# A change to a kernel

A Trainium2 kernel in Tile for eight cores. Each change is traced through the code before it is run; then its result is given, and at the end why.

## The inputs

From the reference program:

~~~python
D_MODEL = 1024
BATCH = 1
SEQ = 1024
DEPTH = 2
N_HEADS = D_MODEL // 128
QK_NOPE_DIM = 64
QK_ROPE_DIM = 32
QK_HEAD_DIM = QK_NOPE_DIM + QK_ROPE_DIM
V_HEAD_DIM = 64
ATTN_WIDTH = N_HEADS * V_HEAD_DIM
Q_LORA_RANK = D_MODEL // 4
KV_LORA_RANK = D_MODEL // 4
ROPE_THETA = 10000.0
Q_BLOCK = 128
FOURIER_WIDTH = D_MODEL // 2
FOURIER_GROUP_DIM = 128
N_FOURIER_GROUPS = FOURIER_WIDTH // FOURIER_GROUP_DIM
N_BRANCHES = 2
NORM_EPS = 1e-6
IN_WIDTH = (Q_LORA_RANK + KV_LORA_RANK + QK_ROPE_DIM + ATTN_WIDTH
            + 2 * FOURIER_WIDTH + N_BRANCHES * D_MODEL)
kernel_name = "hybrid_mla_fourier_gated_encoder"
_drawn_inputs = setup_float32
def setup_float32(seed: int = 0) -> dict:
    key = jax.random.key(0)
    ks = jax.random.split(key, 14)
    L, D = DEPTH, D_MODEL
    def nrm(k, shape, fan_in):
        return jax.random.normal(k, shape, jnp.float32) * fan_in ** -0.5
    def gain(k, shape):
        return 1.0 + 0.05 * jax.random.normal(k, shape, jnp.float32)
    return {
        "x": jax.random.normal(ks[0], (BATCH, SEQ, D), jnp.float32),
        "norm_g": gain(ks[1], (L, D)),
        "w_in": nrm(ks[2], (L, D, IN_WIDTH), D),
        "q_latent_g": gain(ks[3], (L, Q_LORA_RANK)),
        "kv_latent_g": gain(ks[4], (L, KV_LORA_RANK)),
        "w_uq": nrm(ks[5], (L, Q_LORA_RANK, N_HEADS * QK_HEAD_DIM), Q_LORA_RANK),
        "w_ukv": nrm(ks[6], (L, KV_LORA_RANK, N_HEADS * (QK_NOPE_DIM + V_HEAD_DIM)), KV_LORA_RANK),
        "q_head_g": gain(ks[7], (L, QK_HEAD_DIM)),
        "k_head_g": gain(ks[8], (L, QK_HEAD_DIM)),
        "w_attn_proj": nrm(ks[9], (L, ATTN_WIDTH, D), ATTN_WIDTH),
        "w_fourier_proj": nrm(ks[10], (L, FOURIER_WIDTH, D), FOURIER_WIDTH),
        "b_merge": 0.1 * jax.random.normal(ks[11], (L, N_BRANCHES, D), jnp.float32),
        "w_out": nrm(ks[12], (L, D, D), D) * (2 * DEPTH) ** -0.5,
    }
def setup_float32(seed=0):
    import zlib
    import numpy as np
    out = dict(_drawn_inputs(seed))
    spreads = {}
    factors = {'norm_g': 4.523,
     'q_latent_g': 8.0,
     'kv_latent_g': 8.0,
     'w_uq': 3.629,
     'w_ukv': 3.277,
     'q_head_g': 8.0,
     'k_head_g': 8.0,
     'w_attn_proj': 3.274,
     'b_merge': 8.0}
    for name, (base, spread) in spreads.items():
        noise = np.random.default_rng([zlib.crc32(name.encode()), seed]).standard_normal(out[name].shape)
        drawn = base * np.exp(spread * noise) if base else spread * noise
        out[name] = __import__('jax').numpy.asarray(drawn.astype(out[name].dtype))
    for name, factor in factors.items():
        out[name] = (out[name] * factor).astype(out[name].dtype)
    return out
def setup_inputs():
    return {k: jnp.asarray(v).astype(jnp.bfloat16) for k, v in setup_float32(0).items()}
~~~

## The kernel

This version passes the check below.

~~~python
from collections import deque
import numpy as np
from concourse import mybir
import concourse.bass as bass
BF = mybir.dt.bfloat16
F32 = mybir.dt.float32
F16 = mybir.dt.float16
FR = mybir.dt.float32r
AF = mybir.ActivationFunctionType
OP = mybir.AluOpType
AX = mybir.AxisListType
GROUPS = [list(range(8))]
EPS = 1e-6
QK_SCALE = 96.0 ** -0.5
def input_shard_spec():
    return {}
def _tables():
    n = np.arange(128)
    t1 = np.zeros((128, 8, 16, 2))
    for r in range(8):
        k2 = r + 8 * np.arange(16)
        a = 2 * np.pi * np.outer(n, k2) / 128
        t1[:, r, :, 0] = np.cos(a)
        t1[:, r, :, 1] = -np.sin(a)
    t1 = t1.reshape(128, 256) / np.sqrt(128)
    a = 2 * np.pi * np.outer(n, n) / 128
    c, s = np.cos(a) / np.sqrt(128), np.sin(a) / np.sqrt(128)
    t2 = np.concatenate([c, -s, s, c], axis=1)
    tw = np.zeros((8, 128, 2, 128))
    for pid in range(8):
        for j1 in range(8):
            for q in range(16):
                k = pid + 8 * q + 128 * np.arange(8)
                th = 2 * np.pi * j1 * k / 1024
                cols = q + 16 * np.arange(8)
                tw[pid, j1 * 16 + q, 0, cols] = np.cos(th)
                tw[pid, j1 * 16 + q, 1, cols] = np.sin(th)
    tw *= 0.5 / np.sqrt(8)
    inv = 10000.0 ** (-np.arange(16) / 16.0)
    cs = np.zeros((8, 128, 64))
    for pid in range(8):
        ang = ((8 * n + pid)[:, None] * inv[None]).astype(np.float64)
        cs[pid] = np.concatenate([np.cos(ang), np.cos(ang), np.sin(ang), np.sin(ang)], axis=1)
    eye = np.eye(128)
    t16 = np.concatenate([t1, t2], axis=1).astype(np.float16)
    e32 = eye.astype(np.float32)
    ctw = np.concatenate([cs.astype(np.float32), tw.reshape(8, 128, 256).astype(np.float16).view(np.float32)], axis=2)
    return t16, ctw, e32
def kernel(tc, ins, outs):
    nc = tc.nc
    T16, CTW, E32 = _tables()
    t16_d = nc.inline_tensor(T16, name="t16_c")
    ctw_d = nc.inline_tensor(CTW, name="ctw_c")
    e32_d = nc.inline_tensor(E32, name="e32_c")
    pid = nc.sync.partition_id()
    ACT, DVE, POOL, PE = nc.scalar, nc.vector, nc.gpsimd, nc.tensor
    with (
        tc.sbuf_pool(name="const", bufs=1) as cst,
        tc.sbuf_pool(name="wgt", bufs=2) as wp,
        tc.sbuf_pool(name="wg", bufs=8) as wgp,
        tc.sbuf_pool(name="act", bufs=1) as sb,
        tc.sbuf_pool(name="pt", bufs=4) as ptp,
        tc.psum_pool(name="ps", bufs=1) as pp,
    ):
        def psW(name, shape=(128, 512), dt=F32):
            return pp.tile(list(shape), dt, name=name, tag="W", bufs=2)
        def psS(name, shape=(128, 512), dt=F32):
            return pp.tile(list(shape), dt, name=name, tag="S", bufs=2)
        def psT(name, shape=(128, 512), dt=F32):
            return pp.tile(list(shape), dt, name=name, tag="T", bufs=2)
        def psO(name, shape=(128, 512), dt=F32):
            return pp.tile(list(shape), dt, name=name, tag="O", bufs=1)
        def psM(name, shape=(128, 512), dt=F32):
            return pp.tile(list(shape), dt, name=name, tag="M", bufs=1)
        ACT.preload_act_table_set("natural_log_exp_and_others")
        xrow = cst.tile([128, 1024], BF, name="xrow")
        x_own = ins["x"][0].rearrange("(r e) d -> e r d", e=8)[bass.ds(pid, 1)].rearrange("o r d -> (o r) d")
        for h in range(2):
            nc.sync.dma_start(out=xrow[:, 512 * h:512 * h + 512], in_=x_own[:, 512 * h:512 * h + 512])
        e32 = cst.tile([128, 128], F32, name="e32")
        ACT.dma_start(out=e32[:], in_=e32_d[:, :])
        vec = cst.tile([48, 128], BF, name="vec")
        ACT.dma_start(out=vec[0:16, :], in_=ins["norm_g"].rearrange("l (k p) -> (l k) p", p=128))
        ACT.dma_start(out=vec[16:48, :], in_=ins["b_merge"].rearrange("l b (k p) -> (l b k) p", p=128))
        vec2 = cst.tile([4, 96], BF, name="vec2")
        POOL.dma_start(out=vec2[0:2, :], in_=ins["q_head_g"][:, :])
        POOL.dma_start(out=vec2[2:4, :], in_=ins["k_head_g"][:, :])
        vec3 = cst.tile([4, 256], BF, name="vec3")
        POOL.dma_start(out=vec3[0:2, :], in_=ins["q_latent_g"][:, :])
        POOL.dma_start(out=vec3[2:4, :], in_=ins["kv_latent_g"][:, :])
        W = [{}, {}]
        gated = {}
        def gate(key, inst):
            info = mybir.DependencyInfo(mybir.DependencyClass.Sync, mybir.DependencyReason.DATA)
            for d in gated.pop(key, []):
                tc.add_manual_dep(d.ins, inst.ins.name, info, reason="weights after the exchange")
        def load_lat(l):
            w = W[l]["lat"] = wp.tile([128, 8, 544], BF, name="w_lat")
            src = ins["w_in"][l].rearrange("(k p) c -> p k c", p=128)
            for i in range(0, 8, 2):
                nc.sync.dma_start(out=w[:, i:i + 2, :], in_=src[:, i:i + 2, 0:544])
        def load_up(l):
            w = W[l]["ukv"] = wp.tile([128, 2, 1024], BF, name="w_ukv")
            src = ins["w_ukv"][l].rearrange("(k p) c -> p k c", p=128)
            for i in range(2):
                nc.sync.dma_start(out=w[:, i, :], in_=src[:, i, :])
            w = W[l]["uq"] = wp.tile([128, 2, 768], BF, name="w_uq")
            src = ins["w_uq"][l].rearrange("(k p) c -> p k c", p=128)
            for i in range(2):
                nc.sync.dma_start(out=w[:, i, :], in_=src[:, i, :])
        items = [(l, nm) for l in range(2) for nm in ("u", "zf", "za", "g0", "g1", "g2", "fp", "g3", "ap", "o0", "o1")]
        ring = {"next": 0, "free": 8}
        COL0 = {"u": 1056, "zf": 1568, "za": 544, "g0": 3104, "g1": 3616, "g2": 2080, "g3": 2592, "o0": 0, "o1": 512}
        HELD = {(0, "g1"): 0, (0, "g2"): 0, (0, "g3"): 0, (0, "fp"): 0, (1, "ap"): 1, (1, "o0"): 1, (1, "o1"): 1}
        def load_ring(l, nm):
            held = gated.setdefault(HELD[(l, nm)], []) if (l, nm) in HELD else []
            if nm in ("fp", "ap"):
                w = wgp.tile([128, 4, 1024], BF, name="w_" + nm, tag="g")
                src = ins["w_fourier_proj" if nm == "fp" else "w_attn_proj"][l].rearrange("(k p) c -> p k c", p=128)
                for i in range(4):
                    for j in range(2):
                        held.append(nc.sync.dma_start(out=w[:, i, 512 * j:512 * j + 512], in_=src[:, i, 512 * j:512 * j + 512]))
            else:
                w = wgp.tile([128, 8, 512], BF, name="w_" + nm, tag="g")
                src = ins["w_out" if nm[0] == "o" else "w_in"][l].rearrange("(k p) c -> p k c", p=128)
                c0 = COL0[nm]
                for i in range(8):
                    held.append(nc.sync.dma_start(out=w[:, i, :], in_=src[:, i, c0:c0 + 512]))
            W[l][nm] = w
        def refill(done=0):
            ring["free"] += done
            while ring["next"] < len(items) and ring["free"] > 0:
                if items[ring["next"]] == (1, "u"):
                    load_lat(1)
                    load_up(1)
                load_ring(*items[ring["next"]])
                ring["next"] += 1
                ring["free"] -= 1
        load_lat(0)
        load_up(0)
        ctw = cst.tile([128, 192], F32, name="ctw")
        nc.sync.dma_start(out=ctw[:], in_=ctw_d[bass.ds(pid, 1)].rearrange("o r d -> (o r) d"))
        cs = ctw[:, 0:64]
        tw = ctw[:, 64:192].bitcast(F16)
        t16 = cst.tile([128, 768], F16, name="t16")
        nc.sync.dma_start(out=t16[:], in_=t16_d[:, :])
        refill()
        T1 = t16[:, 0:256]
        T2re = t16[:, 256:512]
        T2im = t16[:, 512:768]
        idb = cst.tile([128, 128], BF, name="idb")
        DVE.tensor_copy(idb[:], e32[:])
        idr = cst.tile([128, 128], FR, name="idr")
        id2r = cst.tile([128, 128], FR, name="id2r")
        negi = cst.tile([128, 128], BF, name="negi")
        onesb = cst.tile([128, 2], BF, name="onesb")
        DVE.memset(onesb[:], 1.0)
        ones16 = cst.tile([128, 128], F16, name="ones16")
        POOL.memset(ones16[:], 1.0)
        epst = cst.tile([128, 1], F32, name="epst")
        POOL.memset(epst[:], EPS)
        nmp = cst.tile([128, 8, 128], BF, name="nmp")
        POOL.memset(nmp[:], 0.0)
        va = cst.tile([128, 8, 66], F16, name="va")
        POOL.memset(va[:, :, 64:66], 2.0)
        idh = cst.tile([128, 128], F16, name="idh")
        recvK = cst.tile([128, 8, 128], FR, name="recvK")
        recvQ = [cst.tile([128, 8, 64], FR, name="recvQ%d" % h) for h in range(2)]
        recvO = [cst.tile([64, 8, 64], F16, name="recvO%d" % h) for h in range(2)]
        recvFV = cst.tile([128, 8, 16, 12], F16, name="recvFV")
        POOL.tensor_copy(recvK[96:97, :, :], ones16[96:97, :].unsqueeze(1).broadcast_to([1, 8, 128]))
        warm = cst.tile([128, 512], BF, name="warm")
        DVE.memset(warm[:], 0.0)
        wm_ps = psO("wm_ps")
        for i in range(10):
            PE.matmul(wm_ps[:, :], warm[:, 0:128], warm[:], start=True, stop=True)
        vT = cst.tile([128, 48], F32, name="vT")
        hb = cst.tile([128, 32], F32, name="hb")
        xT = sb.tile([128, 8, 128], F32, name="xT", bufs=2)
        def keep_warm():
            PE.matmul(psT("wm_ps")[:, :], warm[:, 0:128], warm[:], start=True, stop=True)
        filler = deque()
        posts = deque()
        def fill(n=1):
            for _ in range(n):
                late = list(posts)
                posts.clear()
                if filler:
                    filler.popleft()()
                for f in late:
                    f()
        tabs = []
        gl = cst.tile([128, 2, 512], BF, name="gl")
        gh = cst.tile([128, 4, 32], BF, name="gh")
        def latent_gain(l, eng):
            g_ps = psW("gl_ps")
            for i in range(2):
                PE.matmul(g_ps[:, 256 * i:256 * i + 256], idb[0:4, 2 * i + l:2 * i + l + 1].broadcast_to([4, 128]), vec3[:, :], start=True, stop=True)
            eng(gl[:, l, :], g_ps[:, :])
        def head_tables():
            h_ps = psT("h_ps", (128, 1024), BF)
            PE.transpose(h_ps[0:96, 0:4], vec2[:, :], idb[0:4, 0:4])
            hg = cst.tile([96, 4], F32, name="hg")
            DVE.tensor_copy(hg[:], h_ps[0:96, 0:4])
            gqk = cst.tile([96, 2], F32, name="gqk")
            DVE.memset(gqk[64:96, :], 1.0)
            DVE.tensor_tensor(gqk[0:64, :], hg[0:64, 0:2], hg[0:64, 2:4], op=OP.mult)
            b_ps = psT("b_ps")
            for i in range(4):
                PE.matmul(b_ps[:, 32 * i:32 * i + 32], idb[0:4, i:i + 1].broadcast_to([4, 128]), vec2[:, 64:96], start=True, stop=True)
            DVE.tensor_copy(gh[:], b_ps[:, 0:128].rearrange("p (a c) -> p a c", c=32))
            for l in range(2):
                tq = cst.tile([128, 64], F32, name="tq_%d" % l)
                tk = cst.tile([128, 64], F32, name="tk_%d" % l)
                for i in range(2):
                    POOL.tensor_tensor(tk[:, 32 * i:32 * i + 32], cs[:, 32 * i:32 * i + 32], gh[:, 2 + l, :], op=OP.mult)
                    POOL.tensor_tensor(tq[:, 32 * i:32 * i + 32], cs[:, 32 * i:32 * i + 32], gh[:, l, :], op=OP.mult)
                tabs.append((gqk, tq, tk))
        with tc.manual_schedule(engines={mybir.EngineType.PE, mybir.EngineType.Activation, mybir.EngineType.DVE}):
            for l in range(2):
                w = W[l]
                gT = vT[:, 8 * l:8 * l + 8]
                hi = sb.tile([128, 8, 128], BF, name="hi")
                lo = sb.tile([128, 8, 128], BF, name="lo")
                sq = sb.tile([128, 8, 128], BF, name="sq")
                lat = psO("lat")
                kp = psM("kp")
                st = sb.tile([128, 16], F32, name="st", bufs=2)
                dg = sb.tile([128, 128], F16, name="dg")
                ms = psW("ms")
                def ms_mm(k):
                    PE.matmul(ms[:, 0:2], sq[:, k, :], onesb[:], start=k == 0, stop=k == 7)
                def lat_kv(k):
                    for part, src in enumerate((hi, lo)):
                        PE.matmul(kp[:, 0:288], src[:, k, :], w["lat"][:, k, 256:544], start=part == 0 and k == 0, stop=part == 1 and k == 7)
                def lat_ql(k):
                    for part, src in enumerate((hi, lo)):
                        PE.matmul(lat[:, 0:256], src[:, k, :], w["lat"][:, k, 0:256], start=part == 0 and k == 0, stop=part == 1 and k == 7)
                def x_hi(k, src):
                    ACT.activation(hi[:, k, :], src[:, k, :], AF.Copy, scale=gT[:, k:k + 1])
                def x_lo(k, src):
                    DVE.scalar_tensor_tensor(lo[:, k, :], src[:, k, :], gT[:, k:k + 1], hi[:, k, :], op0=OP.mult, op1=OP.subtract)
                if l == 0:
                    vT_ps = psT("vT_ps", (128, 1024), BF)
                    PE.transpose(vT_ps[:, 0:48], vec[:, :], idb[0:48, 0:48])
                    DVE.tensor_copy(vT[:], vT_ps[:, 0:48])
                    x_ps = [psS("x_ps", (128, 4, 128), BF) for h in range(2)]
                    for k in range(8):
                        PE.transpose(x_ps[k // 4][:, k % 4, :], xrow[:, 128 * k:128 * k + 128], idb[:])
                    def x_in(k):
                        DVE.tensor_copy(xT[:, k:k + 2, :], x_ps[k // 4][:, k % 4:k % 4 + 2, :])
                    x_in(0)
                    x_in(2)
                    for k in range(8):
                        x_hi(k, xT)
                        x_lo(k, xT)
                        if k in (0, 1):
                            x_in(4 + 2 * k)
                    for h in range(2):
                        POOL.tensor_tensor(sq[:, 4 * h:4 * h + 4, :], xT[:, 4 * h:4 * h + 4, :], xT[:, 4 * h:4 * h + 4, :], op=OP.mult)
                    for k in range(4):
                        lat_kv(k)
                        lat_ql(k)
                    latent_gain(0, ACT.copy)
                    head_tables()
                    DVE.tensor_scalar_mul(hb[:], vT[:, 16:48], 0.5)
                    DVE.tensor_copy(idr[:], e32[:])
                    DVE.tensor_scalar_mul(id2r[:], e32[:], 2.0)
                    DVE.tensor_scalar_mul(negi[:], e32[:], -1.0)
                    DVE.tensor_copy(idh[:], e32[:])
                    lat_kv(4)
                    lat_ql(4)
                    for k in range(5, 7):
                        lat_kv(k)
                        ms_mm(2 * k - 10)
                        ms_mm(2 * k - 9)
                    for k in range(4, 7):
                        ms_mm(k)
                    lat_ql(5)
                else:
                    xn = sb.tile([128, 8, 128], F32, name="xT", bufs=2)
                    x_ps2s = {}
                    def out_mm(k, i0, i1):
                        if i0 == 0:
                            x_ps2s[k] = psS("x_ps2")
                        c = k % 4
                        for i in range(i0, i1):
                            PE.matmul(x_ps2s[k][:, 0:128], W[0]["o%d" % (k // 4)][:, i, 128 * c:128 * c + 128], mT[:, i, :], start=i == 0, stop=i == 7)
                    for k in range(8 + 1):
                        if k < 8:
                            c = k % 4
                            if k == 0:
                                out_mm(0, 0, 6)
                                out_mm(1, 0, 6)
                                out_mm(0, 6, 8)
                            elif k == 1:
                                out_mm(1, 6, 8)
                            else:
                                out_mm(k, 0, 8)
                            x_ps2 = x_ps2s[k]
                            if c == 3:
                                refill(1)
                            DVE.scalar_tensor_tensor(xn[:, k, :], x_ps2[:, 0:128], 0.5, xT[:, k, :], op0=OP.mult, op1=OP.add)
                            x_hi(k, xn)
                            POOL.tensor_tensor(sq[:, k, :], xn[:, k, :], xn[:, k, :], op=OP.mult)
                        if k >= 1:
                            x_lo(k - 1, xn)
                        if k >= 2:
                            lat_kv(k - 2)
                            if k < 7:
                                lat_ql(k - 2)
                    xT = xn
                    lat_ql(5)
                    for k in range(7):
                        ms_mm(k)
                    lat_ql(6)
                lat_kv(7)
                ms_mm(7)
                if l == 0:
                    lat_ql(6)
                lat_ql(7)
                gqk, tq, tk = tabs[l]
                xg = sb.tile([128, 4, 128], F32, name="xg")
                for k in range(4):
                    POOL.tensor_tensor(xg[:, k, :], xT[:, 4 + k, :], gT[:, 4 + k:5 + k].broadcast_to([128, 128]), op=OP.mult)
                rb = sb.tile([128, 128], F32, name="rb")
                cg = sb.tile([128, 512], F32, name="cg")
                chi = sb.tile([128, 512], BF, name="chi")
                clo = sb.tile([128, 512], BF, name="clo")
                scr = sb.tile([128, 768], F32, name="scr")
                KV, QL = slice(256, 512), slice(0, 256)
                cT = sb.tile([128, 8, 128], BF, name="cT")
                def c_T(c_ps, s_, j):
                    src = (chi, clo)[j]
                    for i in range(2):
                        PE.transpose(c_ps[:, 2 * j + i, :], src[:, s_.start + 128 * i:s_.start + 128 * i + 128], idb[:])
                DVE.tensor_tensor(cg[:, KV], kp[:, 0:256], gl[:, l, KV], op=OP.mult)
                ACT.activation(st[:, 0:1], ms[:, 0:1], AF.Ln, scale=1.0 / 1024, bias=epst[:])
                ACT.activation(st[:, 1:2], st[:, 0:1], AF.Exp, scale=-0.5)
                ACT.copy(chi[:, KV], cg[:, KV])
                DVE.tensor_scalar_mul(dg[:], e32[:], st[:, 1:2])
                DVE.tensor_tensor(clo[:, KV], cg[:, KV], chi[:, KV], op=OP.subtract)
                DVE.tensor_tensor(cg[:, QL], lat[:, 0:256], gl[:, l, QL], op=OP.mult)
                ACT.activation(scr[:, 256:512], lat[:, 0:256], AF.Square, accum_out=st[:, 4:5])
                ACT.copy(chi[:, QL], cg[:, QL])
                c_kv = psT("c_kv", (128, 4, 128), BF)
                keep_warm()
                c_T(c_kv, KV, 0)
                rb_ps = psW("rb_ps")
                PE.matmul(rb_ps[:, 0:128], ones16[:], dg[:], start=True, stop=True)
                c_T(c_kv, KV, 1)
                DVE.tensor_copy(cT[:, 0:4, :], c_kv[:, :, :])
                ACT.copy(rb[:], rb_ps[:, 0:128])
                keep_warm()
                DVE.tensor_tensor(clo[:, QL], cg[:, QL], chi[:, QL], op=OP.subtract)
                c_ql = psW("c_ql", (128, 4, 128), BF)
                c_T(c_ql, QL, 0)
                DVE.tensor_scalar(st[:, 2:3], ms[:, 0:1], EPS / 1024, EPS * EPS, op0=OP.mult, op1=OP.add)
                hn = sb.tile([128, 8, 128], F16, name="hn")
                for k in range(4, 8):
                    POOL.tensor_tensor(hn[:, k, :], xg[:, k - 4, :], rb[:], op=OP.mult)
                ACT.activation(scr[:, 0:256], kp[:, 0:256], AF.Square, accum_out=st[:, 3:4])
                kpe = sb.tile([128, 32], F32, name="kpe")
                ACT.activation(kpe[:], kp[:, 256:288], AF.Copy, scale=st[:, 1:2])
                ACT.activation(st[:, 5:6], st[:, 3:4], AF.Ln, scale=1.0 / 256, bias=st[:, 2:3])
                ACT.activation(st[:, 6:7], st[:, 5:6], AF.Exp, scale=-0.5)
                ACT.activation(st[:, 7:8], st[:, 5:6], AF.Exp, scale=-1.0)
                sqp = sb.tile([128, 32], F32, name="sqp")
                ACT.activation(sqp[:], kpe[:], AF.Square, accum_out=st[:, 8:9])
                ukv = w["ukv"][:].rearrange("p k (h c) -> p k h c", c=128)
                k_ps = psT("k_ps")
                for i in range(4):
                    PE.matmul(k_ps[:, :], cT[:, i, :], ukv[:, i % 2, :, 0:64], start=i == 0, stop=i == 3)
                c_T(c_ql, QL, 1)
                DVE.tensor_copy(cT[:, 4:8, :], c_ql[:, :, :])
                v_ps = psO("v_ps")
                for i in range(4):
                    PE.matmul(v_ps[:, :], cT[:, i, :], ukv[:, i % 2, :, 64:128], start=i == 0, stop=i == 3)
                q_ps = [psS("q_ps0"), psS("q_ps1")]
                for b in range(2):
                    for i in range(4):
                        PE.matmul(q_ps[b][:, 0:384], cT[:, 4 + i, :], w["uq"][:, i % 2, 384 * b:384 * b + 384], start=i == 0, stop=i == 3)
                for k in range(4):
                    DVE.scalar_tensor_tensor(hn[:, k, :], xT[:, k, :], gT[:, k:k + 1], rb[:], op0=OP.mult, op1=OP.mult)
                POOL.tensor_scalar(st[:, 9:10], st[:, 4:5], 1.0 / 256, st[:, 2:3], op0=OP.mult, op1=OP.add)
                POOL.tensor_scalar_mul(st[:, 9:10], st[:, 9:10], EPS)
                kA = sb.tile([128, 32], F32, name="kA")
                kB = sb.tile([128, 32], F32, name="kB")
                POOL.tensor_tensor(kA[:], kpe[:], tk[:, 0:32], op=OP.mult)
                POOL.tensor_tensor(kB[:], kpe[:], tk[:, 32:64], op=OP.mult)
                POOL.tensor_tensor(kA[:, 0:16], kA[:, 0:16], kB[:, 16:32], op=OP.subtract)
                POOL.tensor_tensor(kA[:, 16:32], kA[:, 16:32], kB[:, 0:16], op=OP.add)
                ssh = sb.tile([128, 48], F32, name="ssh", bufs=2)
                sqk = sb.tile([128, 512], F32, name="sqk")
                qA = sb.tile([128, 8, 32], F32, name="qA")
                qB = sb.tile([128, 8, 32], F32, name="qB")
                qp = sb.tile([128, 8, 32], F32, name="qp")
                kn = [sb.tile([128, 4, 96], FR, name="kn%d" % b) for b in range(2)]
                qn = [sb.tile([128, 4, 96], FR, name="qn%d" % b) for b in range(2)]
                rk, rq, rkk = ssh[:, 24:32], ssh[:, 32:40], ssh[:, 40:48]
                qh_ = [q_ps[b][:, 0:384].rearrange("p (h c) -> p h c", c=96) for b in range(2)]
                def q_square(b):
                    ACT.activation(scr[:, 384 * b:384 * b + 384], q_ps[b][:, 0:384], AF.Square)
                    ACT.copy(qp[:, 4 * b:4 * b + 4, :], qh_[b][:, :, 64:96])
                    DVE.reduce_sum(ssh[:, 8 + 4 * b:12 + 4 * b], scr[:, 384 * b:384 * b + 384].rearrange("p (h c) -> p h c", c=96), axis=AX.X)
                    hs = slice(4 * b, 4 * b + 4)
                    POOL.tensor_tensor(qA[:, hs, :], qp[:, hs, :], tq[:, 0:32].unsqueeze(1).broadcast_to([128, 4, 32]), op=OP.mult)
                    POOL.tensor_tensor(qB[:, hs, :], qp[:, hs, :], tq[:, 32:64].unsqueeze(1).broadcast_to([128, 4, 32]), op=OP.mult)
                    POOL.tensor_tensor(qA[:, hs, 0:16], qA[:, hs, 0:16], qB[:, hs, 16:32], op=OP.subtract)
                    POOL.tensor_tensor(qA[:, hs, 16:32], qA[:, hs, 16:32], qB[:, hs, 0:16], op=OP.add)
                def q_rs(b):
                    c = slice(4 * b, 4 * b + 4)
                    ACT.activation(ssh[:, 16 + 4 * b:20 + 4 * b], ssh[:, 8 + 4 * b:12 + 4 * b], AF.Ln, scale=1.0 / 96, bias=st[:, 9:10])
                    ACT.activation(ssh[:, 32 + 4 * b:36 + 4 * b], ssh[:, 16 + 4 * b:20 + 4 * b], AF.Exp, scale=-0.5)
                def q_norm(b):
                    hs = slice(4 * b, 4 * b + 4)
                    DVE.tensor_tensor(qn[b][:, :, 0:64], qh_[b][:, :, 0:64], rq[:, hs].unsqueeze(2).broadcast_to([128, 4, 64]), op=OP.mult)
                    DVE.tensor_tensor(qn[b][:, :, 64:96], qA[:, hs, :], rq[:, hs].unsqueeze(2).broadcast_to([128, 4, 32]), op=OP.mult)
                ACT.activation(sqk[:], k_ps[:, :], AF.Square)
                DVE.reduce_sum(ssh[:, 0:8], sqk[:].rearrange("p (h c) -> p h c", c=64), axis=AX.X)
                DVE.tensor_scalar(ssh[:, 0:8], ssh[:, 0:8], st[:, 7:8], st[:, 8:9], op0=OP.mult, op1=OP.add)
                q_square(0)
                ACT.activation(ssh[:, 16:24], ssh[:, 0:8], AF.Ln, scale=1.0 / 96, bias=epst[:])
                ACT.activation(rk, ssh[:, 16:24], AF.Exp, scale=-0.5)
                DVE.tensor_scalar_mul(rkk, rk, st[:, 6:7])
                for b in range(2):
                    hs = slice(4 * b, 4 * b + 4)
                    DVE.tensor_tensor(
                        kn[b][:, :, 0:64], k_ps[:, 256 * b:256 * b + 256].rearrange("p (h c) -> p h c", c=64),
                        rkk[:, hs].unsqueeze(2).broadcast_to([128, 4, 64]), op=OP.mult)
                    DVE.tensor_tensor(
                        kn[b][:, :, 64:96], kA[:].unsqueeze(1).broadcast_to([128, 4, 32]),
                        rk[:, hs].unsqueeze(2).broadcast_to([128, 4, 32]), op=OP.mult)
                q_square(1)
                q_rs(0)
                q_norm(0)
                q_rs(1)
                q_norm(1)
                sendFV = sb.tile([128, 8, 16, 12], F16, name="sendFV")
                sendK = sb.tile([128, 8, 128], FR, name="sendK")
                sendQ = sb.tile([128, 2, 8, 64], FR, name="sendQ")
                us = sb.tile([128, 512], F16, name="us")
                u_ps = psW("u_ps")
                def u_mm(k0, k1):
                    for k in range(k0, k1):
                        PE.matmul(u_ps[:, :], hn[:, k, :], w["u"][:, k, :], start=k == 0, stop=k == 7)
                def zf_unit(c):
                    if c == 0:
                        zf_ps.append(psM("zf_ps"))
                    for k in range(8):
                        PE.matmul(zf_ps[0][:, 128 * c:128 * c + 128], w["zf"][:, k, 128 * c:128 * c + 128], hn[:, k, :], start=k == 0, stop=k == 7)
                zf_ps = []
                def head_T(src, b):
                    t_ps = psT("t_ps", (128, 4, 128), FR)
                    for i in range(4):
                        PE.transpose(t_ps[0:96, i, :], src[b][:, i, :], idr[:])
                    return t_ps[0:96, :, :].bitcast(F32)
                def four1(b):
                    a_ps = psW("a_ps")
                    for i in range(2):
                        PE.matmul(a_ps[:, 256 * i:256 * i + 256], us[:, 128 * (2 * b + i):128 * (2 * b + i) + 128], T1, start=True, stop=True)
                    (ACT.copy if b == 0 else DVE.tensor_copy)(
                        sendFV[:, :, :, 4 * b:4 * b + 4].rearrange("p r c (j i) -> p j r c i", j=2),
                        a_ps[:, :].rearrange("p (j r c i) -> p j r c i", j=2, r=8, i=2))
                zf_unit(0)
                u_mm(0, 2)
                t_ = head_T(kn, 0)
                ACT.copy(sendK[0:96, 0:4, :], t_)
                zf_unit(1)
                t_ = head_T(kn, 1)
                DVE.tensor_copy(sendK[0:96, 4:8, :], t_)
                with tc.collective(replica_groups=GROUPS, shared_outs=[recvK[:]], sems=1, stream="k") as cc:
                    (rv,) = cc.sems
                    inc = cc.remote_dma_broadcast_einops(recvK[0:96], sendK[0:96], remote_sem=rv, rearrange="R p S f -> S p R f")
                    cc.wait_inc(rv, inc, acquire=[recvK[0:96]])
                u_mm(2, 8)
                sq_out = [sendQ[0:96, :, 4 * b:4 * b + 4, :].rearrange("p t h r -> p h t r") for b in range(2)]
                t_ = head_T(qn, 0)
                ACT.activation(sq_out[0], t_.rearrange("p h (t r) -> p h t r", t=2), AF.Copy, scale=gqk[:, l:l + 1])
                ACT.copy(us[:], u_ps[:, :])
                zf_unit(2)
                t_ = head_T(qn, 1)
                DVE.tensor_scalar_mul(sq_out[1], t_.rearrange("p h (t r) -> p h t r", t=2), gqk[:, l:l + 1])
                for h in range(2):
                    with tc.collective(replica_groups=GROUPS, shared_outs=[recvQ[h][:]], sems=1, stream="q%d" % h) as cc:
                        (rv,) = cc.sems
                        inc = cc.remote_dma_broadcast_einops(recvQ[h][0:96], sendQ[0:96, h], remote_sem=rv, rearrange="R p S f -> S p R f")
                        cc.wait_inc(rv, inc, acquire=[recvQ[h][0:96]])
                zf_unit(3)
                ACT.activation(sendFV[:, :, :, 8:12], v_ps[:, :].rearrange("p (h c i) -> p h c i", c=16, i=4), AF.Copy, scale=st[:, 6:7])
                four1(0)
                four1(1)
                with tc.collective(replica_groups=GROUPS, shared_outs=[recvFV[:]], sems=1, stream="fv") as cc:
                    (rv,) = cc.sems
                    inc = cc.remote_dma_broadcast_einops(
                        recvFV[:].rearrange("p s c i -> p s (c i)"), sendFV[:].rearrange("p s c i -> p s (c i)"),
                        remote_sem=rv, rearrange="R p S f -> S p R f")
                    cc.wait_inc(rv, inc, acquire=[recvFV[:]])
                refill(1)
                zs = {nm: sb.tile([128, 4, 128], F16, name="zs_" + nm) for nm in ("zf", "za")}
                tg = [sb.tile([128, 512], F16, name="tg%d" % j) for j in range(4)]
                mf = sb.tile([128, 2, 512], F16, name="mf")
                fz = sb.tile([128, 4, 128], F16, name="fz")
                gs = sb.tile([128, 4, 256], F16, name="gs")
                cur = {}
                def z_unit(nm, c, l=l, w=w, hn=hn, zs=zs, cur=cur):
                    if c == 0:
                        cur["z"] = psW("z_ps")
                    z_ps = cur["z"]
                    for k in range(8):
                        PE.matmul(z_ps[:, 128 * c:128 * c + 128], w[nm][:, k, 128 * c:128 * c + 128], hn[:, k, :], start=k == 0, stop=k == 7)
                    if c == 3:
                        refill(1)
                        tz = sb.tile([128, 512], F16, name="tz", bufs=2)
                        ACT.activation(tz[:], z_ps[:, :], AF.Tanh, scale=0.5)
                        posts.append(lambda: DVE.scalar_tensor_tensor(zs[nm][:].rearrange("p c r -> p (c r)"), tz[:], 1.0, z_ps[:, :], op0=OP.add, op1=OP.mult))
                def g_unit(j, c, l=l, w=w, hn=hn, tg=tg, cur=cur):
                    if c % 2 == 0:
                        cur["g"] = psW("gp")
                    gp = cur["g"]
                    for k in range(8):
                        PE.matmul(gp[:, 128 * (c % 2):128 * (c % 2) + 128], w["g%d" % j][:, k, 128 * c:128 * c + 128], hn[:, k, :], start=k == 0, stop=k == 7)
                    if c % 2 == 1:
                        for i in range(2):
                            bi = 16 * l + (8, 12, 0, 4)[j] + c - 1 + i
                            ACT.activation(tg[j][:, 128 * (c - 1 + i):128 * (c + i)], gp[:, 128 * i:128 * i + 128], AF.Tanh, scale=0.5, bias=hb[:, bi:bi + 1])
                    if c == 3:
                        refill(1)
                def f2_unit(b, gs=gs):
                    g_ps = psW("g_ps")
                    for i in range(2):
                        for ri, tab in ((0, T2re), (1, T2im)):
                            PE.matmul(g_ps[:, 256 * i:256 * i + 256], recvFV[:].rearrange("p s c i -> p (s c) i")[:, :, 2 * (2 * b + i) + ri], tab,
                                      start=ri == 0, stop=ri == 1)
                    posts.append(lambda: DVE.tensor_copy(gs[:, 2 * b:2 * b + 2, :], g_ps[:, :].rearrange("p (g c) -> p g c", g=2)))
                def f3_unit(gs=gs, fz=fz, zs=zs):
                    f_ps = psW("f_ps")
                    for g_ in range(4):
                        for ri in range(2):
                            PE.matmul(f_ps[:, 128 * g_:128 * g_ + 128], gs[:, g_, 128 * ri:128 * ri + 128], tw[:, 128 * ri:128 * ri + 128], start=ri == 0, stop=ri == 1)
                    posts.append(lambda: DVE.tensor_tensor(fz[:].rearrange("p c r -> p (c r)"), f_ps[:, :], zs["zf"][:].rearrange("p c r -> p (c r)"), op=OP.mult))
                def y_unit(j, c2, w=w, fz=fz, tg=tg, mf=mf, cur=cur):
                    if c2 == 0:
                        cur["y"] = psW("yf_ps")
                    y_ps = cur["y"]
                    for c in (2 * c2, 2 * c2 + 1):
                        for k in range(4):
                            PE.matmul(y_ps[:, 128 * c:128 * c + 128], w["fp"][:, k, 512 * j + 128 * c:512 * j + 128 * c + 128], fz[:, k, :], start=k == 0, stop=k == 3)
                    if c2 == 1:
                        if j == 1:
                            refill(1)
                        posts.append(lambda: DVE.scalar_tensor_tensor(mf[:, j, :], tg[j][:], 1.0, y_ps[:, :], op0=OP.add, op1=OP.mult))
                tz = sb.tile([128, 512], F16, name="tz", bufs=2)
                gate(l, ACT.activation(tz[:], zf_ps[0][:, :], AF.Tanh, scale=0.5))
                DVE.scalar_tensor_tensor(zs["zf"][:].rearrange("p c r -> p (c r)"), tz[:], 1.0, zf_ps[0][:, :], op0=OP.add, op1=OP.mult)
                refill(1)
                for c in range(4):
                    filler.append(lambda c=c, f=z_unit: f("za", c))
                for j in range(2):
                    for c in range(4):
                        filler.append(lambda j=j, c=c, f=g_unit: f(j, c))
                if l == 0:
                    filler.append(lambda: latent_gain(1, ACT.copy))
                for b in range(2):
                    filler.append(lambda b=b, f=f2_unit: f(b))
                for c in range(4):
                    filler.append(lambda j=2, c=c, f=g_unit: f(j, c))
                    if c == 1:
                        filler.append(f3_unit)
                for j in range(2):
                    for c2 in range(2):
                        filler.append(lambda j=j, c=c2, f=y_unit: f(j, c))
                for c in range(4):
                    filler.append(lambda j=3, c=c, f=g_unit: f(j, c))
                fill(6)
                POOL.tensor_copy(va[:, :, 0:64].rearrange("p s (c i) -> p s c i", i=4), recvFV[:, :, :, 8:12])
                mx = sb.tile([128, 8, 2], F32, name="mx", bufs=2)
                sendO = sb.tile([64, 2, 8, 64], F16, name="sendO")
                def pass1(t, hf):
                    s_ps = psS("s_ps")
                    q_t = recvQ[t // 4][0:96, 2 * (t % 4):2 * (t % 4) + 2, :]
                    PE.matmul(s_ps[:, :], q_t, recvK[0:96, 4 * hf:4 * hf + 4, :], start=True, stop=True)
                    DVE.reduce_max(mx[:, t, hf:hf + 1], s_ps[:, :], axis=AX.X)
                def rowmax(qd):
                    ts_ = slice(2 * qd, 2 * qd + 2)
                    DVE.tensor_reduce(nmp[:, ts_, 96:97], mx[:, ts_, :], axis=AX.X, op=OP.max)
                def maxrow(qd):
                    m_ps = psM("m_ps")
                    for i in range(2):
                        PE.matmul(m_ps[:, 128 * i:128 * i + 128], nmp[:, 2 * qd + i, :], negi[:], start=True, stop=True)
                    c0 = 4 * (qd % 2)
                    ACT.copy(recvQ[qd // 2][96:97, c0:c0 + 4, :], m_ps[96:97, 0:256].rearrange("p (t r) -> p t r", t=4))
                pts, o_tiles = {}, {}
                def scores(n):
                    qd, p = n // 4, n % 4
                    c0 = 4 * (qd % 2)
                    st_ps = psT("st_ps")
                    for i in range(2):
                        PE.matmul(st_ps[:, 256 * i:256 * i + 256], recvK[0:97, 2 * p + i, :], recvQ[qd // 2][0:97, c0:c0 + 4, :], start=True, stop=True)
                    pts[n] = ptp.tile([128, 512], F16, name="pt")
                    ACT.activation(pts[n][:], st_ps[:, :], AF.Exp, scale=QK_SCALE)
                def pv(n):
                    qd, p = n // 4, n % 4
                    if p == 0:
                        o_tiles[qd] = psO("o_ps")
                    o_ps = o_tiles[qd]
                    for i in range(2):
                        kt = 2 * p + i
                        for t in range(2):
                            PE.matmul(
                                o_ps[:, 128 * t:128 * t + 66], pts[n][:, 256 * i + 128 * t:256 * i + 128 * t + 128], va[:, kt, :],
                                start=kt == 0 and t == 0, stop=kt == 7, skip_group_check=True)
                    if p == 3:
                        ov = o_ps[:, 0:256].rearrange("p (t c) -> p t c", t=2)
                        rec = sb.tile([128, 2], F32, name="rec", bufs=2)
                        DVE.reciprocal(rec[:], ov[:, :, 64])
                        on = sb.tile([128, 2, 64], F16, name="on", bufs=2)
                        DVE.tensor_tensor(on[:], ov[:, :, 0:64], rec[:].unsqueeze(2).broadcast_to([128, 2, 64]), op=OP.mult)
                        o_tiles[qd] = on
                def out_T(qd):
                    oT_ps = psM("oT_ps", (64, 256), F16)
                    for t in range(2):
                        PE.transpose(oT_ps[:, 128 * t:128 * t + 128], o_tiles[qd][:, t, :], idh[:])
                    c0 = 4 * (qd % 2)
                    DVE.tensor_copy(sendO[:, qd // 2, c0:c0 + 4, :], oT_ps[:, :].rearrange("p (t r) -> p t r", t=4))
                    if qd % 2 == 1:
                        h = qd // 2
                        with tc.collective(replica_groups=GROUPS, shared_outs=[recvO[h][:]], sems=1, stream="o%d" % h) as cc:
                            (rv,) = cc.sems
                            inc = cc.remote_dma_broadcast_einops(recvO[h][:], sendO[:, h], remote_sem=rv, rearrange="R p S f -> S p R f")
                            cc.wait_inc(rv, inc, acquire=[recvO[h][:]])
                for n in range(4):
                    pass1(n // 2, n % 2)
                    if n >= 1:
                        fill(1)
                rowmax(0)
                pass1(2, 0)
                fill(1)
                maxrow(0)
                pass1(2, 1)
                fill(1)
                for n in range(16):
                    scores(n)
                    if n < 10:
                        pass1((n + 6) // 2, n % 2)
                        if n % 4 == 1:
                            rowmax(1 + n // 4)
                    fill({0: 1, 2: 1, 6: 2, 10: 2, 13: 1, 14: 1}.get(n, 0))
                    if n >= 2:
                        pv(n - 2)
                    if n % 4 == 2 and n < 12:
                        maxrow(1 + n // 4)
                    if n % 4 == 3 and n >= 7:
                        out_T(n // 4 - 1)
                pv(14)
                fill(1)
                pv(15)
                fill(1)
                out_T(3)
                if l == 1:
                    xr = sb.tile([128, 8, 128], FR, name="xr", tag="sendK")
                    POOL.tensor_copy(xr[:], xT[:])
                    f_out = []
                    for p in range(4):
                        f_out.append((psT if p < 2 else psS)("f_out"))
                        for c in range(2):
                            PE.matmul(f_out[p][:, 128 * c:128 * c + 128], xr[:, 2 * p + c, :], id2r[:], start=c == 0, stop=False, skip_group_check=True)
                oz = sb.tile([128, 4, 128], F16, name="oz")
                def gate_o(h):
                    ro = recvO[h][:].rearrange("p (a b) r -> p a b r", b=2)
                    for b in range(2):
                        DVE.tensor_tensor(oz[64 * b:64 * b + 64, :, 64 * h:64 * h + 64], ro[:, :, b, :], zs["za"][64 * b:64 * b + 64, :, 64 * h:64 * h + 64], op=OP.mult)
                gate_o(0)
                fill(len(filler) + 1)
                if l == 0:
                    ACT.preload_act_table_set("natural_log_exp_and_others")
                gate_o(1)
                mT = sb.tile([128, 8, 128], F16, name="mT")
                for p in range(4):
                    j, c2 = p // 2, p % 2
                    y_ps = psW("ya_ps")
                    for c in range(2):
                        for k in range(4):
                            PE.matmul(y_ps[:, 128 * c:128 * c + 128], w["ap"][:, k, 256 * p + 128 * c:256 * p + 128 * c + 128], oz[:, k, :], start=k == 0, stop=k == 3)
                    if p == 3:
                        refill(1)
                    ma = sb.tile([128, 256], F16, name="ma", bufs=2)
                    for c in range(2 if p == 3 else 1):
                        n_ = 128 if p == 3 else 256
                        a_, s_ = slice(n_ * c, n_ * c + n_), slice(256 * c2 + n_ * c, 256 * c2 + n_ * c + n_)
                        DVE.scalar_tensor_tensor(ma[:, a_], tg[2 + j][:, s_], 1.0, y_ps[:, a_], op0=OP.add, op1=OP.mult)
                        (DVE if p == 3 else POOL).tensor_tensor(
                            mT[:, 2 * p:2 * p + 2, :].rearrange("p c r -> p (c r)")[:, a_], ma[:, a_], mf[:, j, s_], op=OP.add)
                if l == 1:
                    def out_piece(p, k0, k1):
                        for k in range(k0, k1):
                            PE.matmul(f_out[p][:, 0:256], mT[:, k, :], w["o%d" % (p // 2)][:, k, 256 * (p % 2):256 * (p % 2) + 256], start=False, stop=k == 7, skip_group_check=True)
                    out_piece(0, 0, 6)
                    for p in range(4):
                        out_piece(p, 6 if p == 0 else 0, 8)
                        so = sb.tile([128, 256], BF, name="so", bufs=4)
                        ACT.activation(so[:], f_out[p][:, 0:256], AF.Copy, scale=0.5)
                        ga = wgp.tile([128, 8, 256], BF, name="ga", tag="g")
                        with tc.collective(replica_groups=GROUPS, shared_outs=[ga[:]], sems=1, stream="f%d" % p) as cc:
                            (rv,) = cc.sems
                            inc = cc.remote_dma_broadcast_einops(ga[:], so[:], remote_sem=rv, repeat="R p f -> S p R f")
                            cc.wait_inc(rv, inc, acquire=[ga[:]])
                        nc.sync.dma_start(
                            out=outs[0][0].rearrange("(r e) d -> r e d", e=8)[:, :, 256 * p:256 * p + 256], in_=ga[:])
~~~

## The check

Each version is built for the chip and then run in the instruction-level simulator with its race detector on. The run must end, and the outputs must be finite and agree with the reference within bounds. A version can fail by a data race, a semaphore race, a deadlock, NaN or inf, wrong values, a read of memory that it has not written, or a refusal by the build. The simulator fills memory that was never written with NaN and refuses most reads of bytes that still belong to an earlier tile. Tile gives a tile its slot at its first write; tiles of one tag take their slots in the order in which the code first writes them, while other ready work may be reordered; a deadlock over slots is found when the kernel is built.

## Change 1, to the kernel above

~~~diff
--- before.py
+++ after.py
@@ -95,19 +95,21 @@
             for d in gated.pop(key, []):
                 tc.add_manual_dep(d.ins, inst.ins.name, info, reason="weights after the exchange")
         def load_lat(l):
+            held = gated.setdefault(2, []) if l == 1 else []
             w = W[l]["lat"] = wp.tile([128, 8, 544], BF, name="w_lat")
             src = ins["w_in"][l].rearrange("(k p) c -> p k c", p=128)
             for i in range(0, 8, 2):
-                nc.sync.dma_start(out=w[:, i:i + 2, :], in_=src[:, i:i + 2, 0:544])
+                held.append(nc.sync.dma_start(out=w[:, i:i + 2, :], in_=src[:, i:i + 2, 0:544]))
         def load_up(l):
+            held = gated.setdefault(2, []) if l == 1 else []
             w = W[l]["ukv"] = wp.tile([128, 2, 1024], BF, name="w_ukv")
             src = ins["w_ukv"][l].rearrange("(k p) c -> p k c", p=128)
             for i in range(2):
-                nc.sync.dma_start(out=w[:, i, :], in_=src[:, i, :])
+                held.append(nc.sync.dma_start(out=w[:, i, :], in_=src[:, i, :]))
             w = W[l]["uq"] = wp.tile([128, 2, 768], BF, name="w_uq")
             src = ins["w_uq"][l].rearrange("(k p) c -> p k c", p=128)
             for i in range(2):
-                nc.sync.dma_start(out=w[:, i, :], in_=src[:, i, :])
+                held.append(nc.sync.dma_start(out=w[:, i, :], in_=src[:, i, :]))
         items = [(l, nm) for l in range(2) for nm in ("u", "zf", "za", "g0", "g1", "g2", "fp", "g3", "ap", "o0", "o1")]
         ring = {"next": 0, "free": 8}
         COL0 = {"u": 1056, "zf": 1568, "za": 544, "g0": 3104, "g1": 3616, "g2": 2080, "g3": 2592, "o0": 0, "o1": 512}
@@ -341,8 +343,8 @@
                 DVE.tensor_scalar_mul(dg[:], e32[:], st[:, 1:2])
                 DVE.tensor_tensor(clo[:, KV], cg[:, KV], chi[:, KV], op=OP.subtract)
                 DVE.tensor_tensor(cg[:, QL], lat[:, 0:256], gl[:, l, QL], op=OP.mult)
+                ACT.copy(chi[:, QL], cg[:, QL])
                 ACT.activation(scr[:, 256:512], lat[:, 0:256], AF.Square, accum_out=st[:, 4:5])
-                ACT.copy(chi[:, QL], cg[:, QL])
                 c_kv = psT("c_kv", (128, 4, 128), BF)
                 keep_warm()
                 c_T(c_kv, KV, 0)
@@ -354,7 +356,6 @@
                 keep_warm()
                 DVE.tensor_tensor(clo[:, QL], cg[:, QL], chi[:, QL], op=OP.subtract)
                 c_ql = psW("c_ql", (128, 4, 128), BF)
-                c_T(c_ql, QL, 0)
                 DVE.tensor_scalar(st[:, 2:3], ms[:, 0:1], EPS / 1024, EPS * EPS, op0=OP.mult, op1=OP.add)
                 hn = sb.tile([128, 8, 128], F16, name="hn")
                 for k in range(4, 8):
@@ -371,6 +372,9 @@
                 k_ps = psT("k_ps")
                 for i in range(4):
                     PE.matmul(k_ps[:, :], cT[:, i, :], ukv[:, i % 2, :, 0:64], start=i == 0, stop=i == 3)
+                for k in range(4):
+                    DVE.scalar_tensor_tensor(hn[:, k, :], xT[:, k, :], gT[:, k:k + 1], rb[:], op0=OP.mult, op1=OP.mult)
+                c_T(c_ql, QL, 0)
                 c_T(c_ql, QL, 1)
                 DVE.tensor_copy(cT[:, 4:8, :], c_ql[:, :, :])
                 v_ps = psO("v_ps")
@@ -380,8 +384,6 @@
                 for b in range(2):
                     for i in range(4):
                         PE.matmul(q_ps[b][:, 0:384], cT[:, 4 + i, :], w["uq"][:, i % 2, 384 * b:384 * b + 384], start=i == 0, stop=i == 3)
-                for k in range(4):
-                    DVE.scalar_tensor_tensor(hn[:, k, :], xT[:, k, :], gT[:, k:k + 1], rb[:], op0=OP.mult, op1=OP.mult)
                 POOL.tensor_scalar(st[:, 9:10], st[:, 4:5], 1.0 / 256, st[:, 2:3], op0=OP.mult, op1=OP.add)
                 POOL.tensor_scalar_mul(st[:, 9:10], st[:, 9:10], EPS)
                 kA = sb.tile([128, 32], F32, name="kA")
@@ -556,17 +558,15 @@
                 refill(1)
                 for c in range(4):
                     filler.append(lambda c=c, f=z_unit: f("za", c))
-                for j in range(2):
-                    for c in range(4):
-                        filler.append(lambda j=j, c=c, f=g_unit: f(j, c))
+                for j, c in ((0, 0), (0, 1), (0, 2), (0, 3), (1, 0), (1, 1), (1, 2), (1, 3), (2, 0), (2, 1)):
+                    filler.append(lambda j=j, c=c, f=g_unit: f(j, c))
                 if l == 0:
                     filler.append(lambda: latent_gain(1, ACT.copy))
                 for b in range(2):
                     filler.append(lambda b=b, f=f2_unit: f(b))
-                for c in range(4):
-                    filler.append(lambda j=2, c=c, f=g_unit: f(j, c))
-                    if c == 1:
-                        filler.append(f3_unit)
+                filler.append(lambda f=g_unit: f(2, 2))
+                filler.append(f3_unit)
+                filler.append(lambda f=g_unit: f(2, 3))
                 for j in range(2):
                     for c2 in range(2):
                         filler.append(lambda j=j, c=c2, f=y_unit: f(j, c))
@@ -615,8 +615,10 @@
                         rec = sb.tile([128, 2], F32, name="rec", bufs=2)
                         DVE.reciprocal(rec[:], ov[:, :, 64])
                         on = sb.tile([128, 2, 64], F16, name="on", bufs=2)
-                        DVE.tensor_tensor(on[:], ov[:, :, 0:64], rec[:].unsqueeze(2).broadcast_to([128, 2, 64]), op=OP.mult)
+                        on_i = DVE.tensor_tensor(on[:], ov[:, :, 0:64], rec[:].unsqueeze(2).broadcast_to([128, 2, 64]), op=OP.mult)
                         o_tiles[qd] = on
+                        if l == 0 and qd == 1:
+                            gate(2, on_i)
                 def out_T(qd):
                     oT_ps = psM("oT_ps", (64, 256), F16)
                     for t in range(2):
~~~

### Trace

1. The diff, hunk by hunk.
 - `load_lat` and `load_up`: for `l == 1` each DMA handle goes into `gated[2]`; tags `w_lat`, `w_ukv`, `w_uq` (pool `wgt`, bufs 2).
 - ACT order: `ACT.copy(chi[:, QL], ...)` now precedes the Square of `lat[:, 0:256]` into `scr[:, 256:512]`, `st[:, 4:5]`.
 - `c_T(c_ql, QL, 0)` moves on PE from before the `k_ps` matmuls to after them (tag W, bufs 2).
 - The DVE loop writing `hn[:, 0:4, :]` moves before the copy of `cT[:, 4:8, :]`.
 - Fillers: g2's columns 0 and 1 move before the f2 units; `f3_unit` now falls between g2 columns 2 and 3. Tag W.
 - `pv`: the `on` multiply is named `on_i`; for `l == 0`, `qd == 1` it calls `gate(2, on_i)`.

2. Is `gated[2]` full when `gate(2, on_i)` pops it? The ring starts with 8 free, so items 0 to 7 (u, zf, za, g0, g1, g2, fp, g3 of layer 0) load first. `refill(1)` after the fv collective loads (0,ap), the one after `zf` loads (0,o0), and `z_unit` c=3 loads (0,o1). `g_unit(0,3)` then meets `items[11] == (1, "u")` and calls `load_lat(1)` and `load_up(1)`: 4 + 2 + 2 = 8 handles. That unit is filler 8. `fill(6)` runs 1 to 6, and the first `pass1` loop runs 7, 8, 9 at n=1, 2, 3. The gate fires at `pv(7)`, called in the trip n=9 of the main loop. All eight are in the list. Key 2 collides with neither `gate(0)` nor `gate(1)`.

3. Can the held DMAs close a cycle? `add_manual_dep(d.ins, inst.ins.name, ...)` makes the DMA wait for the named instruction, the same direction as the gates on `tz`. Suppose SP stands still at `load_lat(1)` until `on_i`. What does `on_i` need? `o_ps` through pv(7), `pts`, `va`, `recvK`, `recvQ`, `recvFV`, and whatever stands before it on PE, ACT and DVE, fillers included. The layer-0 weights those fillers read (za, g0, g1, g2) were all issued before `load_lat(1)`, and those with key 0 are released by layer 0's `tz`, which precedes the fillers. The K, Q and FV exchanges are traced before the fillers. Behind the held DMAs come (1,u), (1,zf) and on, read only in layer 1, and the `recvO` exchanges. The first of these is traced in `out_T(1)`, which itself reads `on` of qd 1. Nothing that `on_i` needs stands behind the held loads.

4. The slots for those loads: `wgt` has bufs=2 with one tile per tag per layer, so `w_lat` of layer 1 has its own slot. The "g" ring keeps its order (u, zf, za, ...), as `load_ring` and its refill sequence are unaltered. Readers in layer 1 (`lat_kv`, `k_ps`, `q_ps` matmuls) have an ordinary dependency on the DMA writes; a later load costs time only.

5. ACT swap. `chi[:, QL]` needs `cg[:, QL]` from the DVE line directly above. That DVE line needs `lat` from PE and stands on DVE behind the line of `clo[:, KV]`, which needs `chi[:, KV]`, earlier on ACT. No loop. Square still writes `st[:, 4:5]` before `POOL.tensor_scalar(st[:, 9:10], st[:, 4:5], ...)`, and still reads `lat` before `v_ps` takes the single O bank. The DVE and ACT reads of the `lat` bank come in the same relative order as before, and Tile orders accesses to one bank by two engines.

6. Moved `c_T(c_ql, QL, 0)`. The W tiles `ms`, `rb_ps`, `c_ql`, `u_ps` are first written in that order as before. At the new place `rb_ps` has been read by `ACT.copy(rb[:], ...)` and `ms` by DVE's `st[:, 2:3]` line, both earlier on their queues, so a slot is free. Its sources `chi` and `clo` QL are written above. Both halves, four 128-column BF blocks or 1 KiB, are written before `DVE.tensor_copy(cT[:, 4:8, :], c_ql[:, :, :])`. The `k_ps` matmuls read only `cT[:, 0:4]`.

7. Moved `hn` loop. Does any input arrive later than its new place? `rb` comes from the earlier ACT copy; `xT` and `gT` are long written. DVE then waits for PE's `c_ql` transposes, which need `clo[:, QL]`, ahead of the loop on DVE. PE reads `hn` first in `zf_unit(0)`, after all of it. The loop writes columns 0 to 3 and POOL writes 4 to 7, so they stay disjoint. The layer-0 `hn` was last read by fillers, drained by `fill(len(filler) + 1)`.

8. Filler order, layer 0: 1-4 za, 5-8 g0, 9-12 g1, 13-14 g2 columns 0-1, 15 `latent_gain`, 16-17 f2, 18 g2 c=2, 19 f3, 20 g2 c=3, 21-24 y, 25-28 g3. The old count is 4+8+1+2+5+4+4 = 28; the new one is 4+10+1+2+3+4+4 = 28. Columns 0 to 3 of j=2 each occur once.

9. Posts run one filler late: `fill` copies `posts`, pops a unit, then runs the copies. Is `gs` written before f3 reads it? f2(1) is 17; its post runs after 18, before 19. Yes, with exactly one unit between. Is `fz` written before y reads it? f3 is 19; its post runs after 20, before 21. Again exactly one. In layer 1, without `latent_gain`, the same neighbours stand, merely numbered one lower.

10. `f3_unit` inside the pair g2 c=2, c=3: `cur["g"]` keeps the `gp` tile, as f3 does not touch that key. W has two slots: `g_ps`(0), `g_ps`(1), `gp`, `f_ps` in turn. `gp` takes the slot freed by the copy of `g_ps`(0), traced after 17. `f_ps` takes the one of `g_ps`(1), freed by the copy traced after 18. During f3 both slots are held; c=3 needs no new tile. `yf_ps` at 21 finds `gp` freed by the tanh of 20 or `f_ps` freed by the `fz` post. At 13-14 `gp` stays open from n=2 to n=6, and scores, pass1, pv and maxrow use tags T, S, O, M only.

11. Accumulation in `gp`: each 128-column group runs k=0 to 7 complete before the next starts, and f3 writes another bank. The Trainium skill states that a `first_mm` clears bits, not data, so column 2's finished sums survive c=3's start.

12. New names: `on_i` is used in the same call, `l` is the current loop value since `pv` is called within its trip, and the handle is used as `inst.ins` as with the ACT gate. Operands are unaltered, so no legality question arises.

13. No fault was found. The riskiest change is holding eight SP loads on a later DVE instruction; what closes it is that the layer-0 loads and exchanges needed by `on_i` are traced before `load_lat(1)`, and `out_T(1)` follows `on_i`. The tightest data order is `fz` before `y_unit`, closed by `for f in late: f()` after g2 c=3. The forecast is a pass; a residual risk is a deadlock in how the builder orders the held loads.

Verdict before the run: it passes the check (chance of passing: 90 in 100).

### Result

The version passed the check.

## Why change 1 passed

A near version read memory that it had not written, or went out of bounds:

~~~text
concourse.bass_interp.WorkerFailure: Worker process crashed during simulation: 1 (exit code 1), 2 (exit code 1), 3 (exit code 1), 4 (exit code 1), 5 (exit code 1), 6 (exit code 1), 7 (exit code 1), 8 (exit code 1)
Worker 1 raised RuntimeError: Attempt to read data for sbuf tensor gs_620 (id: 91) accessed memory that's uninitialized
(The other workers' errors are in this exception's `raised`, and on stderr.)
~~~

From that version to this one:

~~~diff
--- before.py
+++ after.py
@@ -559,12 +559,13 @@
                 for c in range(4):
                     filler.append(lambda c=c, f=z_unit: f("za", c))
-                for j in range(3):
-                    for c in range(4):
-                        filler.append(lambda j=j, c=c, f=g_unit: f(j, c))
+                for j, c in ((0, 0), (0, 1), (0, 2), (0, 3), (1, 0), (1, 1), (1, 2), (1, 3), (2, 0), (2, 1)):
+                    filler.append(lambda j=j, c=c, f=g_unit: f(j, c))
                 if l == 0:
                     filler.append(lambda: latent_gain(1, ACT.copy))
                 for b in range(2):
                     filler.append(lambda b=b, f=f2_unit: f(b))
+                filler.append(lambda f=g_unit: f(2, 2))
                 filler.append(f3_unit)
+                filler.append(lambda f=g_unit: f(2, 3))
                 for j in range(2):
                     for c2 in range(2):
~~~

The place where it could most easily break is the late `posts` queue. `fill` does `late = list(posts)`, runs the next unit, and only then runs `late`. So the copy that `f2_unit(1)` queues into `gs[:, 2:4, :]` is traced after the unit that follows it, and a reader of `gs` may come second at the earliest. In this version `filler.append(lambda f=g_unit: f(2, 2))` stands between `f2_unit(1)` and `f3_unit`, so the copy is traced before `f3_unit` reads `gs`. In the same way `f(2, 3)` stands between `f3_unit` and the first `y_unit`, so the multiply into `fz` is traced before `y_unit` reads it.

The near version ran all twelve units of g0, g1 and g2 before `f2_unit` and put `f3_unit` directly after `f2_unit(1)`. Its `f3_unit` was therefore traced before the copy of groups 2 and 3. Within the manual schedule a read traced before its write gets no dependency on it. The message, "sbuf tensor gs_620 ... uninitialized", names that tensor. There `fz` had the same fault, with `y_unit` next after `f3_unit`; the message stops earlier, so that one is not shown by the run. The rule comes from the code of `fill`.

On a chip. No chip run of this version is shown, and a pass in the simulator leaves that open.

The trace in hindsight. The forecast was right. Step 9 decided it: it counted one unit between `f2_unit(1)` and `f3_unit`, and one between `f3_unit` and the first `y_unit`, and named the late run of posts as the reason. The near version's message confirms that the first of these spacings is needed; the second rests on the code of `fill`. Recounted: eight held handles, 28 fillers in layer 0 before and after, `on_i` gated in the trip n=9 with 15 fillers run by then. The pass settles the doubt left at the end about a deadlock from the held SP loads: the build found none. No step rested on left-out lines.

To carry over. When units in a queue defer their writes by one unit, check after any reordering that at least one other unit stands between each producer and the unit that reads its deferred result.
